# A change to a kernel

A Trainium2 kernel in raw Bass. Each change is traced through the code before it is run; then its result is given, and at the end why.

## The inputs

From the reference program:

~~~python
D_MODEL = 2048
BATCH = 1
SEQ = 512
DEPTH = 1
DEC_BATCH = 8
DEC_SEQ = 4
PAST_LEN = 2048
PAGE_SIZE = 128
A_HEADS = 16
A_HEAD_DIM = 64
A_WIDTH = A_HEADS * A_HEAD_DIM
DECAY_RANK = 64
ICLR_RANK = 64
A_COLS = 4 * A_WIDTH + DECAY_RANK + ICLR_RANK
GN_EPS = 64e-5
B_HEADS = 16
B_KV_HEADS = 4
B_GROUP = B_HEADS // B_KV_HEADS
B_HEAD_DIM = 64
B_WIDTH = B_HEADS * B_HEAD_DIM
B_KV_WIDTH = B_KV_HEADS * B_HEAD_DIM
B_COLS = 2 * B_WIDTH + 6 * B_KV_WIDTH + 3 * B_HEADS
CMP_BLOCK = 32
CMP_STRIDE = 16
SEL_BLOCK = 64
N_SELECT = 16
N_LOCAL = 2
WINDOW = 512
Q_BLOCK = 128
SEL_Q_BLOCK = 16
FORCED_SCORE = 1e4
ATTN_SCALE = B_HEAD_DIM ** -0.5
IN_COLS = A_COLS + B_COLS + 2 * D_MODEL
RMS_EPS = 1e-6
NEG = -1e30
kernel_name = 'hybrid_rwkv7_nsa_step'
~~~

The reference program's inputs, by name, type and shape:

~~~text
x_prompt: float32 [1, 512, 2048]
x_sample: float32 [8, 4, 2048]
cache_cmp_kv: float32 [1, 160, 128, 2, 4, 64]
cache_sel_kv: float32 [1, 160, 128, 2, 4, 64]
cache_win_kv: float32 [1, 8, 512, 2, 4, 64]
state_rwkv: float32 [1, 8, 16, 64, 64]
state_shift: float32 [1, 8, 4224]
page_table: int32 [8, 16]
norm_in: float32 [1, 2048]
w_in: float32 [1, 2048, 11952]
mu_shift: float32 [1, 4224]
w0: float32 [1, 1024]
w_up: float32 [1, 64, 1024]
a0: float32 [1, 1024]
a_up: float32 [1, 64, 1024]
k_k: float32 [1, 1024]
k_a: float32 [1, 1024]
r_k: float32 [1, 16, 64]
gn_w: float32 [1, 1024]
gn_b: float32 [1, 1024]
cmp_pos_k: float32 [1, 32, 64]
cmp_pos_v: float32 [1, 32, 64]
w_cmp_k: float32 [1, 64, 64]
w_cmp_v: float32 [1, 64, 64]
w_pa: float32 [1, 1024, 2048]
w_pb: float32 [1, 1024, 2048]
w_o: float32 [1, 2048, 2048]
norm_out: float32 [2048]
~~~

## The kernel

This version passes the check below. Parts that the changes do not touch are left out, as marked.

~~~python
from contextlib import ExitStack
import numpy as np
import concourse.bass as bass
from concourse import mybir
F32 = mybir.dt.float32
F32R = mybir.dt.float32r
I32 = mybir.dt.int32
ALU = mybir.AluOpType
ACT = mybir.ActivationFunctionType
AX = mybir.AxisListType
P = 128
D_MODEL = 2048
KD = D_MODEL // P
SEQ, DEC_B, DEC_T = 512, 8, 4
NS = DEC_B * DEC_T
NT = SEQ + NS
HALF = NT // 2
PAST, PAGE = 2048, 128
N_PAGES = PAST // PAGE
N_POOL = DEC_B * N_PAGES * 5 // 4
A_WIDTH, A_COLS = 1024, 4224
HD = 64
# ... lines 23 to 34 left out
def same_engine(eng, sem):
    count = [0]
    def link(ins):
        count[0] += 1
        ins.then_inc(sem, 1)
        eng.wait_ge(sem, count[0])
        return ins
    def restart():
        eng.sem_clear(sem)
        count[0] = 0
    link.restart = restart
    return link
# ... lines 47 to 49 left out
FRONT_CHUNKS, KEY_CHUNKS, PROMPT_CHUNKS = 45, 70, 82
# ... lines 51 to 62 left out
PIECES = 8
HALF_PIECES = 4
KH = KD // 2
N_RAW, N_SPLIT = 2, 3
class Shared:
# ... lines 68 to 76 left out
        self.W = Projection(nc, A, self, acc)
        self.stage_ended, self.n_ended = nc.alloc_semaphore("stage_ended"), 0
    def end(self, eng, sem, count):
        if sem is not None:
            eng.wait_ge(sem, count)
        eng.sem_inc(self.stage_ended, 1)
    def enter(self, eng):
        eng.wait_ge(self.stage_ended, 4 * self.n_ended)
        eng.wait_ge(*self.pe_end)
class Projection:
    def __init__(self, nc, A, T, acc):
        sem = nc.alloc_semaphore
        self.nc, self.A, self.T, self.acc = nc, A, T, acc
        self.w_in = [sem(f"w_in{j}") for j in range(N_RAW)]
        self.w_hi, self.w_lo, self.half_done, self.evac_done = (
            sem(n) for n in ("w_hi", "w_lo", "half_done", "evac_done"))
    def stage(self, first, last):
        self.h0, self.h1, self.s0, self.s1 = 2 * first, 2 * last, first, last
        self.h_ahead, self.h_load = (min(self.h1 + n, 2 * N_CHUNK) for n in (2, 2 + N_RAW))
        return self
    def load(self, sp, h):
# ... lines 98 to 106 left out
    def low(self, eng, h):
        eng.wait_ge(self.w_hi, h + 1)
        if h >= N_SPLIT:
            eng.wait_ge(self.half_done, h - N_SPLIT + 1)
        eng.tensor_tensor(self.T.Wl[h % N_SPLIT][:, :, :], self.T.raw[h % N_RAW][:, :, :],
                                     self.T.Wh[h % N_SPLIT][:, :, :].bitcast(F32), ALU.subtract).then_inc(self.w_lo, 1)
    def piece(self, pe, g):
        s, part = divmod(g, PIECES)
# ... lines 115 to 133 left out
CH = 64
# ... lines 135 to 137 left out
STRIDE = 16
# ... lines 139 to 178 left out
        for name, b0, nb, eng, gap in PAIR_JOBS:
# ... lines 180 to 185 left out
    for name, b0, nb, eng, gap in END_JOBS:
# ... lines 187 to 190 left out
    for k, (i, name, b0, nb, eng, _) in enumerate(jobs):
# ... lines 192 to 197 left out
def rwkv(nc, A, T, block):
    place, done_at, out_at, held, bank_of = job_tables()
    with ExitStack() as ctx:
        sb = lambda name, shape: ctx.enter_context(nc.sbuf_tensor(name, shape, F32))
        sem = nc.alloc_semaphore
        bank = ctx.enter_context(nc.psum_tensor("rbank", [P, 4, 512], F32))
        W, acc = T.W.stage(0, FRONT_CHUNKS), T.W.acc
# ... lines 205 to 227 left out
        kk, k2, kb, rk = (sb(n, [P, SEQ]) for n in ("kk", "k2", "kb", "rk"))
        rn, bonus, oc, sqk, osq, osd = kk, lora_in[:, 0:SEQ], kb, Ei, Ei, E0
        oT, gate = sb("oT", [P, SEQ]), sb("gate", [P, SEQ])
        tok6, tail = sb("tok6", [NS, 6, P]), sb("tail", [N_LAST, 4, P])
        S, Sd, S_nat = [sb(f"S{j}", [P, P]) for j in range(2)], sb("Sd", [P, P]), sb("S_nat", [P, P])
# ... lines 233 to 243 left out
        W.x_ready = xl_ready
# ... lines 245 to 252 left out
        gated, turned_ready, derived, first_u = (sem("r_" + n) for n in ("gated", "turned_ready", "derived", "first_u"))
# ... lines 254 to 280 left out
            def background(upto):
                while loads[0] < W.h_load and HALF_PIECES * (loads[0] - 4) <= upto:
                    W.load(sp, loads[0])
                    loads[0] += 1
# ... lines 285 to 296 left out
            def background(upto):
                while stores[0] < len(plain) and (plain[stores[0]] + 1) * PIECES <= upto:
                    n, s = stores[0], plain[stores[0]]
                    c = ORDER[s]
                    pool.wait_ge(W.evac_done, s + 1)
                    pool.dma_start(A["uT"][c * P:c * P + P, :], T.ub[n % 2][:, :]).then_inc(stored[n % 2], 16)
                    stores[0] += 1
# ... lines 304 to 348 left out
        def _(dve):
# ... lines 350 to 358 left out
            for k in range(KD + 1):
# ... lines 360 to 362 left out
                if k:
                    dve.wait_ge(xh_ready, k)
                    tt(xl[:, k - 1, :], xT[:, k - 1, :], xh[:, k - 1, :].bitcast(F32), ALU.subtract).then_inc(xl_ready, 1)
# ... lines 366 to 368 left out
            lows = [2]
            def background(upto):
                while lows[0] < W.h_ahead and HALF_PIECES * (lows[0] - 2) <= upto:
                    W.low(dve, lows[0])
                    lows[0] += 1
# ... lines 374 to 385 left out
            ts(par2[:, :, 0:4], par[:, :, MU:MU + 4], -1.0, 1.0, ALU.mult, ALU.add).then_inc(par_ready, 1)
# ... lines 387 to 389 left out
            def mix_pieces(p):
                def one(f):
                    dve.wait_ge(scaled, 1 + 4 * p + f + 1)
                    last = mix(in4[:, f, :], u4[:, f, :], par[:, p, MU + f:MU + f + 1], shift[:, p, f, :])
                    last.then_inc(mixed, 1)
                return [lambda f=f: one(f) for f in range(4)]
            def operand_pieces(i, p):
# ... lines 397 to 400 left out
                def shifted_sum():
                    tt(E0[:, :], cum[:, :], sw[:, 0:SEQ], ALU.subtract).then_inc(cum_ready, 1)
# ... lines 403 to 427 left out
                def scaled_kk():
                    tt(KR[:, :, 0, :], by(kk[:, :]), by(E0[:, :]), ALU.mult).then_inc(operands, 1)
# ... lines 430 to 439 left out
            def centered(i):
                dve.wait_ge(pe_jobs, done_at[i, "mean"])
                tt(oc[:, :], oT[:, :], bank[:, bank_of[i, "mean"], :], ALU.subtract).then_inc(ev_dve, 1)
            def normal_pieces(i):
# ... lines 444 to 454 left out
                def gate_it():
                    tt(oT[:, :], oc[:, :], gate[:, :], ALU.mult).then_inc(o_ready, 1)
                return [*[lambda q=q: inverse(q) for q in range(4)], scaled, shifted, gate_it]
            for i in range(8):
# ... lines 459 to 479 left out
                tt(m["ImD"][:, :, :], over(m_I), m["D"][:, :, :], ALU.subtract).then_inc(derived, 1)
                dve.wait_ge(pe_jobs, done_at[i, "DT2"])
                link(v.tensor_copy(m["DT2"][:, :, :], pb("DT2")))
                dve.sem_inc(ev_dve, 1)
                tt(m["IpDT2"][:, :, :], m["DT2"][:, :, :], over(m_I), ALU.add).then_inc(derived, 1)
                def g_quarter(q):
                    dve.wait_ge(pe_jobs, done_at[i, f"G{q}"])
                    src = bank[:, bank_of[i, f"G{q}"], :].rearrange("p (n c) -> p n c", c=P)
                    tt(G[:, q % 2, 4 * (q // 2):4 * (q // 2) + 4, :], src,
                       m_G[:, None, :].to_broadcast([P, 4, P]), ALU.mult).then_inc(ev_dve, 1)
# ... lines 490 to 494 left out
                dve.sem_inc(ev_dve, 1)
                tt(m["IpDT4"][:, :, :], m["DT4"][:, :, :], over(m_I), ALU.add).then_inc(derived, 1)
# ... lines 497 to 501 left out
                tt(m["IpD8"][:, :, :], pb("D8"), over(m_I), ALU.add).then_inc(ev_dve, 1)
# ... lines 503 to 506 left out
                dve.wait_ge(pe_jobs, done_at[i, "bonus"])
                tt(bonus, bank[:, bank_of[i, "bonus"], :], u4[:, V_, 0:SEQ], ALU.mult).then_inc(ev_dve, 1)
# ... lines 509 to 512 left out
                dve.sem_inc(ev_dve, 1)
                tt(m["ImET"][:, :, :], over(m_I), m["ET"][:, :, :], ALU.subtract).then_inc(derived, 1)
                dve.wait_ge(gate_ready, i + 1)
                tt(gate[:, :], gate[:, :], u4[:, G_, 0:SEQ], ALU.mult).then_inc(gated, 1)
                got("E2")
                tt(m["IpE2"][:, :, :], pb("E2"), over(m_I), ALU.add).then_inc(ev_dve, 1)
# ... lines 519 to 525 left out
                for n in range(NCH):
                    here, there = S[n % 2], S[(n + 1) % 2]
                    last_p = chunk_decay[:, n:n + 1]
                    if n:
# ... lines 530 to 532 left out
                        stt(out=UV[0:CH, n, :].rearrange("p (h i) -> p h i", h=2),
                            in0=bank[0:CH, bank_of[i, f"U{n}"], 0:P].rearrange("p (h i) -> p h i", h=2), scalar=-1.0,
                            in1=W2[:, :, n, :], op0=ALU.mult, op1=ALU.subtract).then_inc(ev_dve, 1)
# ... lines 536 to 541 left out
                    for h, hp in enumerate((slice(0, CH), slice(CH, P))):
                        dst, src = there[hp, h * CH:(h + 1) * CH], bank[hp, bank_of[i, f"S{n}"], 0:CH]
                        if n:
                            last = stt(out=dst, in0=src, scalar=last_p[hp], in1=Sd[hp, h * CH:(h + 1) * CH],
                                       op0=ALU.mult, op1=ALU.add)
                        else:
                            last = ts(dst, src, last_p[hp], None, ALU.mult)
                    last.then_inc(ev_dve, 1)
# ... lines 550 to 559 left out
        def _(act):
# ... lines 561 to 570 left out
            f(two(rs), acc[0][:, :, 0:HALF], ACT.Sqrt, bias=eps[:, 0:1], scale=1.0 / D_MODEL).then_inc(rs_ready, 1)
# ... lines 572 to 595 left out
            def background(upto):
                while True:
                    at_high = HALF_PIECES * (highs[0] - 2) if highs[0] < W.h_ahead else 1 << 20
                    at_evac = PIECES * (evacs[0] + 1) if evacs[0] < FRONT_CHUNKS else 1 << 20
                    if min(at_high, at_evac) > upto:
                        return
                    if at_evac <= at_high:
                        evacuate(evacs[0])
                        evacs[0] += 1
                    else:
                        W.high(act, highs[0])
                        highs[0] += 1
# ... lines 608 to 638 left out
            def head_sqrt(i, p):
                taken(act, (i, "knorm"))
                f(rn[:, :], rn[:, :], ACT.Sqrt).then_inc(knorm_sqrt, 1)
# ... lines 642 to 666 left out
            def deviation(i):
                out(i, "var", osd[:, :], None, ACT.Sqrt, bias=epsg[:, 0:1])
                act.wait_ge(ev_act, out_at[i, "var"][1])
                act.sem_inc(std_ready, 1)
# ... lines 671 to 675 left out
            for i in range(8):
# ... lines 677 to 704 left out
                f(gate[:, :], u4[:, G_, 0:SEQ], ACT.Sigmoid).then_inc(gate_ready, 1)
                if i < 7:
# ... lines 707 to 709 left out
                    act.wait_ge(gated, i + 1)
# ... lines 711 to 718 left out
                for h, name in enumerate(("W2a", "W2b")):
                    last = f(UV[0:CH, 0, h * CH:(h + 1) * CH], bank[0:CH, bank_of[i, name], 0:CH], ACT.Copy, scale=-1.0)
                last.then_inc(first_u, 1)
# ... lines 722 to 752 left out
            def background(upto):
                while pieces[0] < min(upto, FRONT_CHUNKS * PIECES):
                    W.piece(pe, pieces[0])
                    pieces[0] += 1
# ... lines 757 to 930 left out
def rest(nc, A, T, block):
# ... lines 932 to 935 left out
    with ExitStack() as ctx:
        sb = lambda name, shape: ctx.enter_context(nc.sbuf_tensor(name, shape, F32))
        ps = lambda name, shape: ctx.enter_context(nc.psum_tensor(name, shape, F32))
        sem = nc.alloc_semaphore
        tpf = [ps(f"b_tpf{i}", [P, 4, P]) for i in range(2)]
        tps, ps_c = ps("b_tps", [P, 512]), ps("b_ps_c", [P, 4, P])
        W = T.W.stage(FIRST, KEY_CHUNKS)
# ... lines 943 to 945 left out
        X = [sb(f"b_rows{j}", [P, N_PAGES, STRIDE, 32]) for j in range(2)]
# ... lines 947 to 960 left out
        enter = T.enter
# ... lines 962 to 1080 left out
        def _(dve):
# ... lines 1082 to 1095 left out
            def shifted(out, by_page):
# ... lines 1097 to 1100 left out
                last = out.shape[1] - 1
# ... lines 1102 to 1104 left out
                chained(v.tensor_copy(out[:, last, :, n - 1], c0[:, last, :, n - 1]))
                dve.wait_ge(chain, count[0])
            def sample_step(b, s):
                if s == 0:
                    if b == 0:
                        enter(dve)
                        dve.wait_ge(consts, 64)
                    dve.wait_ge(rows_in[b % 2], 16 * N_PAGES * (b // 2 + 1))
                weighted(s, pos_s, X[b % 2][:, :, s, :], lambda half: C[half][:, :].rearrange("p (q x) -> p q x", q=N_PAGES))
                if s == STRIDE - 1:
                    dve.wait_ge(chain, count[0])
                    dve.sem_inc(x_used, 1)
# ... lines 1117 to 1120 left out
                    dve.sem_inc(pooled_ready, 1)
            def prompt_step(k, s):
# ... lines 1123 to 1127 left out
                if s == STRIDE - 1:
                    shifted(pooled_p[:, None, 2 * k:2 * k + 2, :],
                            lambda c: c[:, None, 0:2 * N].rearrange("p q (g n) -> p q g n", g=2))
                    dve.sem_inc(prompt_ready, 1)
            for h in range(W.h0, W.h1):
                if h + 2 < W.h_ahead:
                    W.low(dve, h + 2)
                for (u, s), at in zip(STEPS, AT):
                    if at == h - W.h0:
# ... lines 1137 to 1140 left out
            T.end(dve, W.w_lo, W.h_ahead)
        @block.tensor
        def _(pe):
            mm = nc.tensor.matmul
            def transposes(s):
                f = s - FIRST
                pe.wait_ge(W.evac_done, s + 1)
                if f == 0:
                    enter(pe)
# ... lines 1150 to 1158 left out
            def product(b):
                n = place_of[b]
                if n:
                    pe.wait_ge(kv_ready, n)
                else:
                    pe.wait_ge(consts, 64)
                if b == DEC_B:
                    N = SEQ // STRIDE
                    pe.wait_ge(prompt_ready, 2)
                    for kp in range(2):
                        mm(ps_c[:, kp, 0:N], wbd[:, 0, :], pooled_p[:, kp, :], start=True, stop=True)
                    for kp in range(2, 4):
                        ins = mm(ps_c[0:N, kp, :], pooled_p[:, kp, :], wbd[:, 1, :], start=True, stop=True)
                else:
                    pe.wait_ge(pooled_ready, b + 1)
                    x, k, v = pooled[b % 2], slice(0, HD), slice(HD, P)
                    for g2, rows in enumerate((k, v)):
                        mm(ps_c[rows, 0:2, :], w_kv[k, :], x[k, g2:G_KV:2, :], start=True, stop=True)
                    for g in range(G_KV):
                        ins = mm(ps_c[:, 2 + g // 2, g % 2 * HD:(g % 2 + 1) * HD], x[v, g, :], w_kv[v, :],
                                 start=True, stop=True)
                ins.then_inc(proj_mm, 1)
            for h in range(W.h0, W.h1):
                s = h // 2
                for q in range(HALF_PIECES):
                    W.piece(pe, HALF_PIECES * h + q)
                    if h % 2 == 0 and q == 2 and s - 1 in KV:
                        transposes(s - 1)
                for b, at in PRODUCTS:
                    if h - W.h0 == at + 1:
                        product(b)
        T.n_ended, T.pe_end = 2, (W.half_done, W.h1)
def rwkv_samples(nc, A, ctx):
    sb = lambda name, shape: ctx.enter_context(nc.sbuf_tensor(name, shape, F32))
    sem = nc.alloc_semaphore
    X = sb("sx", [P, DEC_T, 6, HD])
    tab = sb("stab", [P, 5, HD])
    S, prod = (sb(n, [P, HD, HD]) for n in ("sS", "s_prod"))
    w, kraw, sq, kk, b, k2, rk, o, gate = (
        sb("s_" + n, [P, DEC_T, HD]) for n in ("w", "kraw", "sq", "kk", "b", "k2", "rk", "o", "gate"))
    oc = kraw
    ss, mean, var, bonus = (sb("s_" + n, [P, DEC_T]) for n in ("ss", "mean", "var", "bonus"))
    sa, eps = sb("s_sa", [P, HD]), sb("s_eps", [P, 1])
# ... lines 1202 to 1208 stand in the diff
    def load(eng):
        eng.dma_start(X[:, :, :, :], A["smp"].rearrange("h (b t) f -> (h b) (t f)", t=DEC_T)
                      .rearrange("p (t f d) -> p t f d", t=DEC_T, f=6)).then_inc(loaded, 16)
        eng.dma_start(tab[:, :, :], A["stab"]).then_inc(loaded, 16)
# ... lines 1213 to 1219 stand in the diff
                      o[:, :, :].rearrange("p t d -> p (t d)")).then_inc(sent, 16)
        eng.wait_ge(sent, 32)
    def act_before(act):
# ... lines 1223 to 1232 stand in the diff
    def pool_steps(pool, between):
# ... lines 1234 to 1240 stand in the diff
            between()
# ... lines 1242 to 1296 stand in the diff
    def dve_before(dve):
        link = same_engine(dve, chain)
        vv.memset(eps[:, :], GN_EPS)
        dve.wait_ge(loaded, 32)
        link(tt(kraw[:, :, :], k, over_t(0), ALU.mult))
        link(tt(sq[:, :, :], kraw[:, :, :], kraw[:, :, :], ALU.mult))
        link(red(ss[:, :], sq[:, :, :]))
        ts(ss[:, :], ss[:, :], 1e-24, None, ALU.max).then_inc(norm_in, 1)
# ... lines 1305 to 1321 stand in the diff
        link(red(mean[:, :], o[:, :, :]))
        link(ts(mean[:, :], mean[:, :], 1.0 / HD, None, ALU.mult))
        link(tt(oc[:, :, :], o[:, :, :], over_d(mean), ALU.subtract))
        link(tt(sq[:, :, :], oc[:, :, :], oc[:, :, :], ALU.mult))
        red(var[:, :], sq[:, :, :]).then_inc(var_in, 1)
        dve.wait_ge(act_done, 4)
        link(vv.reciprocal(var[:, :], var[:, :]))
        link(tt(oc[:, :, :], oc[:, :, :], over_d(var), ALU.mult))
        link(tt(oc[:, :, :], oc[:, :, :], over_t(3), ALU.mult))
# ... lines 1331 to 1348 stand in the diff
            order += [("S0", u + 1), ("S1", u + 1)]
        gaps[len(order)] = 2 * u
        order += [("T0", u), ("T1", u)]
        gaps[len(order)] = 2 * u + 1
        if w + 1 < len(ROWS) and t in (1, 3):
# ... lines 1354 to 1359 left out
    n, at = {"act": 0, "dve": 0}, START_PIECES
    for k, job in enumerate(order):
        if k in gaps:
            at = START_PIECES + (gaps[k] + 1) * rest // (2 * NU)
# ... lines 1364 to 1368 left out
def attend_prompt(nc, A, T, block):
    place, done_at, out_at, bank_of, held = prompt_jobs()
    with ExitStack() as ctx:
        sb = lambda name, shape: ctx.enter_context(nc.sbuf_tensor(name, shape, F32))
        sem = nc.alloc_semaphore
        bank = ctx.enter_context(nc.psum_tensor("a_bank", [P, 4, 512], F32))
        W = T.W.stage(KEY_CHUNKS, PROMPT_CHUNKS)
# ... lines 1376 to 1378 left out
        vv = [sb(f"a_v{j}", [P, 2, N_TILE, HD]) for j in range(2)]
# ... lines 1380 to 1382 left out
        S, PT = ([sb(f"a_{n}{j}", [P, 2, SEQ]) for j in range(2)] for n in ("S", "PT"))
        Sc, PTc = ([sb(f"a_{n}{j}", [P, N_TILE, N_CMP_PAD]) for j in range(2)] for n in ("Sc", "PTc"))
        mx, sums, inv, coef = (sb("a_" + n, [P, 4, 2]) for n in ("mx", "sums", "inv", "coef"))
        cmx, csum, cinv = (sb("a_" + n, [P, 2, N_TILE]) for n in ("cmx", "csum", "cinv"))
        part, tiny = [sb(f"a_part{j}", [P, HD]) for j in range(2)], sb("a_tiny", [P, 1])
        out = [sb(f"a_out{j}", [P, N_TILE, REP, HD]) for j in range(2)]
        row_in, keys_in, values_in = ([sem(f"a_{n}{j}") for j in range(2)] for n in ("row_in", "keys_in", "values_in"))
        gates_in, gates_ready, zeroed = sem("a_gates_in"), sem("a_gates_ready"), sem("a_zeroed")
        pe_jobs, ev_act, ev_dve = sem("a_pe_jobs"), sem("a_ev_act"), sem("a_ev_dve")
        exp_done, c_exp, inv_ready, cinv_ready, coef_ready = (
# ... lines 1393 to 1399 stand in the diff
        def keys(t):
            return (t + 1) * P
        def taken(eng, *jobs):
            for e, sem_ in (("act", ev_act), ("dve", ev_dve)):
                counts = [out_at[j][1] for j in jobs if j is not None and out_at[j][0] == e]
# ... lines 1405 to 1415 left out
        def _(sp):
# ... lines 1417 to 1422 left out
            def load_values(g):
                j = g % 2
                dma = lambda dst, src: sp.dma_start(dst, src).then_inc(values_in[j], 16)
                for k, col in enumerate((COL_S, COL_W)):
                    c = col + 2 * P - 48 * P + g * HD
                    dma(vv[j][:, k, :, :], A["u_tok"][:, :, c:c + HD])
# ... lines 1429 to 1436 left out
            enter(sp)
# ... lines 1438 to 1440 left out
            loads = [W.h0 + 4]
            def background(upto):
                while loads[0] < W.h_load and HALF_PIECES * (loads[0] - W.h0 - 4) <= upto:
                    W.load(sp, loads[0])
                    loads[0] += 1
            for w in range(len(ROWS)):
                last = N_TILE * w + N_TILE - 1
# ... lines 1448 to 1455 left out
                background(place["S1", last])
            background(PROMPT_PIECES)
            taken(sp, ("O", NU - 1))
            sp.dma_start(A["obN"][:, :, 3 * REP * HD:], out[1][:, :, :, :].rearrange("p t r d -> p t (r d)")).then_inc(sent, 16)
            store_samples(sp)
            sp.wait_ge(sent, 16 * G_KV)
            T.end(sp, None, 0)
        @block.gpsimd
        def _(pool):
            enter(pool)
            for j in range(2):
# ... lines 1467 to 1483 stand in the diff
                lows[0] += 1
            T.end(pool, W.w_lo, W.h_ahead)
        @block.scalar
        def _(act):
            f = nc.scalar.activation
            highs, evacs = [W.h0 + 2], [W.s0]
# ... lines 1490 to 1497 left out
            def background(upto):
                while True:
                    at_high = HALF_PIECES * (highs[0] - W.h0 - 2) if highs[0] < W.h_ahead else 1 << 20
                    at_evac = PIECES * (evacs[0] - W.s0 + 1) if evacs[0] < W.s1 else 1 << 20
                    if min(at_high, at_evac) > upto:
                        return
                    if at_evac <= at_high:
                        evacuate(evacs[0])
                        evacs[0] += 1
                    else:
                        W.high(act, highs[0])
                        highs[0] += 1
            def exps(u):
                w, t = divmod(u, N_TILE)
                for k in range(2):
                    background(place[f"S{k}", u])
                    taken(act, (f"S{k}", u))
                    f(S[u % 2][:, k, 0:keys(t)], S[u % 2][:, k, 0:keys(t)], ACT.Exp, scale=-1.0,
                      bias=mx[:, u % 4, k:k + 1], accum_out=sums[:, u % 4, k:k + 1]).then_inc(exp_done, 1)
# ... lines 1517 to 1528 left out
                    .then_inc(ev_act, 1)
            background(4)
            enter(act)
            load_row(act, 0)
# ... lines 1533 to 1543 stand in the diff
            act.wait_ge(tiny_set, 1)
            row_exps(0)
            exps(0)
            row_turned(0)
            for u in range(NU):
# ... lines 1549 to 1566 left out
            background(PROMPT_PIECES)
            samples_act_end(act)
# ... lines 1569 to 1572 left out
        def _(dve):
            v = nc.vector
            link = same_engine(dve, chain)
            def maxes(u):
                w, t = divmod(u, N_TILE)
                for k in range(2):
                    job = (f"S{k}", u)
                    dve.wait_ge(pe_jobs, done_at[job])
                    v.tensor_tensor_reduce(
                        out=S[u % 2][:, k, 0:keys(t)], in0=bank[:, bank_of[job], 0:keys(t)],
                        in1=bias[w % 2][:, SEQ - keys(t):SEQ], scale=-1.0, scalar=3e38,
                        op0=ALU.add, op1=ALU.min, accum_out=mx[:, u % 4, k:k + 1]).then_inc(ev_dve, 1)
            def row_maxes(w):
                dve.wait_ge(pe_jobs, done_at["C", w])
                for t in range(N_TILE):
                    last = v.tensor_tensor_reduce(
                        out=Sc[w % 2][:, t, :], in0=bank[:, bank_of["C", w], t * N_CMP_PAD:(t + 1) * N_CMP_PAD],
                        in1=cbias[w % 2][:, t, :], scale=-1.0, scalar=LOWEST,
                        op0=ALU.add, op1=ALU.min, accum_out=cmx[:, w % 2, t:t + 1])
                last.then_inc(ev_dve, 1)
# ... lines 1593 to 1595 left out
            def outs(u):
# ... lines 1597 to 1602 left out
                link(v.tensor_scalar(part[u % 2][:, :], o(0), inv[:, u % 4, 0:1], gates[:, t, 16 + w:17 + w],
                                     ALU.mult, ALU.mult))
                dve.wait_ge(coef_ready, u + 1)
                link(v.scalar_tensor_tensor(out=part[u % 2][:, :], in0=o(1), scalar=coef[:, u % 4, 0:1],
                                            in1=part[u % 2][:, :], op0=ALU.mult, op1=ALU.add))
                v.scalar_tensor_tensor(out=out[g % 2][:, t, r, :], in0=o(2), scalar=coef[:, u % 4, 1:2],
# ... lines 1609 to 1616 stand in the diff
            dve.wait_ge(gates_ready, 1)
            for u in range(NU):
# ... lines 1619 to 1626 stand in the diff
                v.tensor_copy(PT[u % 2][:, 1, 0:keys(t)], bank[:, bank_of["T1", u], 0:keys(t)]).then_inc(ev_dve, 1)
                if w + 1 < len(ROWS) and t == 1:
                    row_maxes(w + 1)
                if u:
                    outs(u - 1)
# ... lines 1632 to 1638 stand in the diff
        def _(pe):
            mm = nc.tensor.matmul
            pieces = [0]
            def background(upto):
                while pieces[0] < upto:
                    W.piece(pe, PIECES * W.s0 + pieces[0])
                    pieces[0] += 1
# ... lines 1646 to 1679 left out
            def values(u):
# ... lines 1681 to 1685 left out
                for k in range(2):
                    for n in range(t + 1):
                        mm(b[:, k * HD:(k + 1) * HD], PT[u % 2][:, k, n * P:(n + 1) * P], vv[w // REP % 2][:, k, n, :],
# ... lines 1689 to 1691 left out
            background(START_PIECES)
            enter(pe)
# ... lines 1694 to 1708 left out
            background(PROMPT_PIECES)
# ... lines 1710 to 1713 left out
SAMPLE_PIECES, SAMPLE_START, SAMPLE_END = PIECES * (N_CHUNK - PROMPT_CHUNKS), 40, 8
BANK_A, BANK_O = 2, 3
def sample_jobs():
# ... lines 1717 to 1727 left out
    place, done, out, bank, held, last = {}, {}, {}, {}, {}, {}
# ... lines 1729 to 1745 left out
def attend_samples(nc, A, T, block):
    order, place, done_at, out_at, bank_of, held = sample_jobs()
    W = T.W.stage(PROMPT_CHUNKS, N_CHUNK)
    with ExitStack() as ctx:
        sb = lambda name, shape: ctx.enter_context(nc.sbuf_tensor(name, shape, F32))
        sem = nc.alloc_semaphore
# ... lines 1752 to 1757 left out
        bias, S = sb("d_bias", [P, S_END]), sb("d_S", [P, S_WNEW])
# ... lines 1759 to 1767 left out
        sums, den, coef = sb("d_sums", [P, 7]), sb("d_den", [P, 2]), sb("d_coef", [P, 2])
# ... lines 1769 to 1783 left out
        enter = T.enter
# ... lines 1785 to 1851 left out
        def _(act):
# ... lines 1853 to 1862 left out
            def background(upto):
                while True:
                    at_load = HALF_PIECES * (loads[0] - W.h0 - 4) + 2 if loads[0] < W.h_load else 1 << 20
                    at_high = HALF_PIECES * (highs[0] - W.h0 - 2) if highs[0] < W.h_ahead else 1 << 20
                    at_evac = PIECES * (evacs[0] - W.s0 + 1) if evacs[0] < W.s1 else 1 << 20
                    if min(at_load, at_high, at_evac) > upto:
                        return
                    if at_load <= min(at_high, at_evac):
                        W.load(act, loads[0])
                        loads[0] += 1
                    elif at_evac <= at_high:
                        evacuate(evacs[0])
                        evacs[0] += 1
                    else:
                        W.high(act, highs[0])
                        highs[0] += 1
# ... lines 1879 to 1895 left out
            def store(bp):
# ... lines 1897 to 1899 left out
            enter(act)
# ... lines 1901 to 1913 left out
            for g2 in range(2):
                rows = slice(g2 * HD, (g2 + 1) * HD)
                for gp in range(2):
                    ins = f(q[rows, :, gp, g2 * 16:(g2 + 1) * 16].rearrange("p b (t r) -> p b t r", r=REP),
                            q_raw[rows, gp, :, :].rearrange("p r (b t) -> p b t r", t=DEC_T), ACT.Copy)
# ... lines 1919 to 1924 left out
            for bp in range(N_BP):
                background(place["W", bp])
                act.wait_ge(w_max, bp + 1)
                f(S[:, S_WIN:S_SEL], S[:, S_WIN:S_SEL], ACT.Exp, scale=-1.0, bias=wmn[:, 2:3], accum_out=sums[:, 5:6])
                f(Sn[bp % 2][:, 0, :], Sn[bp % 2][:, 0, :], ACT.Exp, scale=-1.0, bias=wmn[:, 2:3], accum_out=sums[:, 6:7])\
# ... lines 1930 to 1934 left out
                if bp:
                    store(bp - 1)
# ... lines 1937 to 1940 left out
                f(Sn[bp % 2][:, 1, :], Sn[bp % 2][:, 1, :], ACT.Exp, scale=-1.0, bias=smn[:, 0:1], accum_out=sums[:, 4:5])\
                    .then_inc(n_exp, 1)
                for n in range(4):
                    tile = S[:, S_SEL + 512 * n:S_SEL + 512 * (n + 1)]
                    f(tile, tile, ACT.Exp, scale=-1.0, bias=smn[:, 0:1], accum_out=sums[:, n:n + 1]).then_inc(s_exp, 1)
                if bp:
                    act.wait_ge(pe_jobs, done_at["Pn", bp - 1])
                out(("Tn", bp), PTn[:, :, :], bank[0:DEC_T, bank_of["Tn", bp], 0:2 * P].rearrange("p (k n) -> p k n", k=2))
# ... lines 1949 to 1951 left out
            store(N_BP - 1)
# ... lines 1953 to 1957 left out
        def _(dve):
            v = nc.vector
            tt, ts, stt, ttr = v.tensor_tensor, v.tensor_scalar, v.scalar_tensor_tensor, v.tensor_tensor_reduce
            link = same_engine(dve, chain)
            lows = [W.h0 + 2]
            def background(upto):
                while lows[0] < W.h_ahead and HALF_PIECES * (lows[0] - W.h0 - 2) <= upto:
                    W.low(dve, lows[0])
                    lows[0] += 1
# ... lines 1967 to 1970 left out
            def lowest(out, a, b, into):
                return ttr(out=out, in0=a, in1=b, scale=-1.0, scalar=3e38, op0=ALU.add, op1=ALU.min, accum_out=into)
            def small(bp):
                b = got(("sm", bp))
                lowest(Sc[:, :], b[:, 0:P], bias[:, S_CMP:S_END], cmn[:, 0:1])
                lowest(Sn[bp % 2][:, 0, :], b[:, P:P + DEC_T], bias[:, S_WNEW:S_SNEW], wnew_mn[bp % 2][:, 0:1])
                tt(Sn[bp % 2][:, 1, :], b[:, P + DEC_T:P + 2 * DEC_T], bias[:, S_SNEW:S_CMP], ALU.add).then_inc(ev_dve, 1)
# ... lines 1978 to 1981 left out
            def select(bp):
# ... lines 1983 to 1985 left out
                link(tt(score[:, :], score[:, :], selc[:, 1, :], ALU.add))
                si = score[:, None, :].to_broadcast([P, N_SEL, N_SEL])
                sj = score[:, :, None].to_broadcast([P, N_SEL, N_SEL])
                link(tt(above[:, :, :], si, sj, ALU.is_equal))
                link(tt(above[:, :, :], above[:, :, :], lower[:, :, :], ALU.mult))
                link(v.reduce_sum(tied[:, :], above[:, :, :], axis=AX.X))
                link(tt(above[:, :, :], si, sj, ALU.is_gt))
                link(v.reduce_sum(rank[:, :], above[:, :, :], axis=AX.X))
                link(tt(rank[:, :], rank[:, :], tied[:, :], ALU.add))
                link(ts(mb[:, :], rank[:, :], N_SELECT - 0.5, NEG, ALU.is_gt, ALU.mult))
            background(4)
            enter(dve)
            v.memset(q[:, :, :, :], 0.0).then_inc(zeroed, 1)
            background(SAMPLE_START)
            dve.wait_ge(gates_spread, 1)
            link(tt(row_gates, bank[:, BANK_A, 0:4 * N_GATE].rearrange("p (x h) -> p x h", h=16),
                    own_head[:, None, :].to_broadcast([P, 12, 16]), ALU.mult))
            link(v.reduce_sum(gates[:, :, :].rearrange("p b c -> p (b c)"), row_gates, axis=AX.X))
            dve.sem_inc(gates_set, 1)
# ... lines 2005 to 2009 left out
            for bp in range(N_BP):
# ... lines 2011 to 2013 left out
                for n in range(4):
                    a = S_SEL + 512 * n
                    tt(S[:, a:a + 512], got((f"K{n}", bp)), bias[:, a:a + 512], ALU.add).then_inc(ev_dve, 1)
# ... lines 2017 to 2022 left out
                lowest(tiles, tiles, mb[:, 0:N_SEL - 1, None].to_broadcast([P, N_SEL - 1, SEL_BLOCK]), smn[:, 0:1])
                link(lowest(Sn[bp % 2][:, 1, :], Sn[bp % 2][:, 1, :], mb[:, N_SEL - 1:N_SEL].to_broadcast([P, DEC_T]), smn[:, 1:2]))
# ... lines 2025 to 2033 left out
                v.reduce_sum(den[:, 0:1], sums[:, 0:5], axis=AX.X)
                link(tt(den[:, 1:2], sums[:, 5:6], sums[:, 6:7], ALU.add))
# ... lines 2036 to 2040 left out
                link(stt(out=flat, in0=b[:, P:2 * P], scalar=coef[:, 1:2], in1=flat, op0=ALU.mult, op1=ALU.add))
                stt(out=flat, in0=b[:, 2 * P:3 * P], scalar=gates[:, bp, 0:1], in1=flat, op0=ALU.mult, op1=ALU.add)\
# ... lines 2043 to 2047 left out
                stt(out=o[bp % 2][:, :], in0=acc[:, 1, :], scalar=gmask[:, 1:2], in1=o[bp % 2][:, :], op0=ALU.mult, op1=ALU.add)\
# ... lines 2049 to 2052 left out
        def _(pe):
            mm = nc.tensor.matmul
            pieces = [0]
            def background(upto):
                while pieces[0] < upto:
                    W.piece(pe, PIECES * W.s0 + pieces[0])
                    pieces[0] += 1
# ... lines 2060 to 2062 left out
            def small(b, bp):
                pe.wait_ge(kc_in, 32 * (bp + 1))
                for b2, gp in PAIRS:
                    at = 2 * bp + b2
                    mm(b[rows(b2, gp), 0:P], q[:, at, gp, :], kC[:, b2, gp, :], start=True, stop=True)
                    for k in range(2):
                        c = P + k * DEC_T
                        ins = mm(b[rows(b2, gp), c:c + DEC_T], q[:, at, gp, :], kN[:, k, gp, at * DEC_T:(at + 1) * DEC_T],
# ... lines 2071 to 2163 left out
def merge_and_out(nc, A):
    with ExitStack() as ctx:
        sb = lambda name, shape, dt=F32: ctx.enter_context(nc.sbuf_tensor(name, shape, dt))
        sem = nc.alloc_semaphore
        o_lo = sb("m_o_lo", [P, KD, NT], F32R)
        w = [sb(f"m_w{j}", [P, KD, P]) for j in range(2)]
        w_hi, w_lo = ([sb(f"m_w_{n}{j}", [P, KD, P], F32R) for j in range(2)] for n in ("hi", "lo"))
        gates = [sb(f"m_gates{j}", [P, 2, NT]) for j in range(2)]
        prod = sb("m_prod", [P, 2, NT])
# ... lines 2173 to 2196 left out
        chain, settled, ones_set, gated = sem("m_chain"), sem("m_settled"), sem("m_ones_set"), sem("m_gated")
# ... lines 2198 to 2242 left out
        def _(act):
# ... lines 2244 to 2265 left out
            with act.Fori(0, 8) as i:
                for j in range(2):
                    c = i * 2 + j
                    act.wait_ge(gates_in[j], i * 16 + 16)
                    f(gates[j][:, :, :], gates[j][:, :, :], ACT.Sigmoid).then_inc(gated, 1)
# ... lines 2271 to 2289 left out
            f(two(prod[:, 0, :]), sum_sq[:, :, 0:HALF], ACT.Sqrt, bias=eps[:, 0:1], scale=1.0 / D_MODEL).then_inc(rooted, 1)
        @block.vector
        def _(dve):
# ... lines 2293 to 2295 left out
            dve.sem_inc(multiplied, 2)
# ... lines 2297 to 2321 left out
            with dve.Fori(0, 8) as i:
                for j in range(2):
# ... lines 2324 to 2326 left out
                    dve.wait_ge(gated, c + 1)
# ... lines 2328 to 2331 left out
                    v.tensor_tensor(prod[:, 0, :], prod[:, 0, :], prod[:, 1, :], ALU.add).then_inc(m_sum, 1)
                    dve.wait_ge(m_hi_done, c + 1)
                    one = lambda t: t[:, bass.ds(c, 1), :].rearrange("p a n -> p (a n)")
                    v.tensor_tensor(one(m_lo), prod[:, 0, :], one(m_hi).bitcast(F32), ALU.subtract).then_inc(m_lo_done, 1)
                    dve.wait_ge(m_lo_done, c + 1)
            def add_residual(c, j):
# ... lines 2338 to 2341 left out
                v.tensor_tensor(two(dst), ps[j][0][:, :, 0:HALF], two(xr[:, j, :]), ALU.add).then_inc(added, 1)
# ... lines 2343 to 2358 left out
        def _(pe):
            mm = nc.tensor.matmul
            pe.sem_inc(mm_done, 1)
            pe.sem_inc(summed, 2)
# ... lines 2363 to 2374 left out
            def product(out, j, tiles, x_hi, x_lo):
                parts = ((w_hi[j], x_hi), (w_hi[j], x_lo), (w_lo[j], x_hi))
                for k in tiles:
                    for n, (a, x) in enumerate(parts):
                        for half in range(2):
                            ins = mm(out[:, half, 0:HALF], a[:, k, :], x[:, k, half * HALF:(half + 1) * HALF],
                                     start=(k == tiles[0] and n == 0), stop=(k == tiles[-1] and n == 2))
                return ins
            with pe.Fori(0, 8) as i:
                for j in range(2):
# ... lines 2385 to 2387 left out
                    pe.sem_inc(settled, 1)
                    product(ps[j][0], j, range(KW), o_hi, o_lo)
                    product(ps[j][1], j, range(KW, KD), o_hi, o_lo).then_inc(mm_done, 1)
            pe.wait_ge(m_lo_done, N_OUT)
            pe.wait_ge(ones_set, 1)
            def square_sum(n, j):
                pe.wait_ge(squared, n + 1)
                pe.sem_inc(settled, 1)
# ... lines 2396 to 2399 left out
            def y_chunk(c, j):
# ... lines 2401 to 2405 left out
                pe.sem_inc(settled, 1)
                product(ps[j][0], j, range(KD), m_hi, m_lo).then_inc(mm_done, 1)
# ... lines 2408 to 2418 left out
        before = nc.snapshot_sems()
# ... lines 2420 to 2558 left out
~~~

## The check

Each version is built for the chip and then run in the instruction-level simulator with its race detector on. The run must end, and the outputs must be finite and agree with the reference within bounds. A version can fail by a data race, a semaphore race, a deadlock, NaN or inf, wrong values, a read of memory that it has not written, or a refusal by the build. The simulator fills memory that was never written with NaN and refuses most reads of bytes that still belong to an earlier tile.

## Change 1, to the kernel above

~~~diff
--- before.py
+++ after.py
@@ -1202,7 +1202,8 @@
     loaded, chain, act_done, ready = sem("s_loaded"), sem("s_chain"), sem("s_act_done"), sem("s_ready_in")
     norm_in, var_in, pool_chain, stepped = sem("s_norm_in"), sem("s_var_in"), sem("s_pool_chain"), sem("s_stepped")
     o_done, sent, state_in = sem("s_o_done"), sem("s_sent"), sem("s_state_in")
-    low_chain, low_stepped = sem("s_low_chain"), sem("s_low_stepped")
+    last_dim = lambda t, i: t[:, i, None, :].to_broadcast([P, HD, HD])
+    over_j = lambda t: t[:, :, None].to_broadcast([P, HD, HD])
     over_d = lambda t: t[:, :, None].to_broadcast([P, DEC_T, HD])
     over_t = lambda k: tab[:, None, k, :].to_broadcast([P, DEC_T, HD])
     r, k, v, g, sw, a = (X[:, :, f, :] for f in range(6))
@@ -1213,7 +1214,6 @@
         eng.dma_start(S[:, :, :], A["state"]).then_inc(state_in, 16)
     def store(eng):
         eng.wait_ge(stepped, 1)
-        eng.wait_ge(low_stepped, 1)
         eng.dma_start(A["s_rwkv"], S[:, :, :]).then_inc(sent, 16)
         eng.wait_ge(o_done, 1)
         eng.dma_start(A["oS"].rearrange("h n d -> (h n d)").rearrange("(p n) -> p n", p=P),
@@ -1223,10 +1223,9 @@
         f = nc.scalar.activation
         act.wait_ge(loaded, 32)
         f(w[:, :, :], sw, ACT.Exp, scale=DECAY_SCALE).then_inc(act_done, 1)
+        act.wait_ge(norm_in, 1)
+        f(ss[:, :], ss[:, :], ACT.Sqrt).then_inc(act_done, 1)
         f(gate[:, :, :], g, ACT.Sigmoid).then_inc(act_done, 1)
-    def act_root(act):
-        act.wait_ge(norm_in, 1)
-        nc.scalar.activation(ss[:, :], ss[:, :], ACT.Sqrt).then_inc(act_done, 1)
     def act_after(act):
         act.wait_ge(var_in, 1)
         nc.scalar.activation(var[:, :], var[:, :], ACT.Sqrt, bias=eps[:, 0:1], scale=1.0 / HD).then_inc(act_done, 1)
@@ -1234,7 +1233,7 @@
         tt = nc.gpsimd.tensor_tensor
         chained = same_engine(pool, pool_chain)
         pool.wait_ge(ready, 1)
-        pool.wait_ge(act_done, 2)
+        pool.wait_ge(act_done, 1)
         pool.wait_ge(state_in, 16)
         def link(ins):
             chained(ins)
@@ -1242,55 +1241,24 @@
         def row_sums(out):
             n = HD // 2
             while n > 1:
-                link(tt(top(prod)[:, :, 0:n], top(prod)[:, :, 0:n], top(prod)[:, :, n:2 * n], ALU.add))
+                link(tt(prod[:, :, 0:n], prod[:, :, 0:n], prod[:, :, n:2 * n], ALU.add))
                 n //= 2
-            return tt(out, top(prod)[:, :, 0], top(prod)[:, :, 1], ALU.add)
-        top = lambda x: x[:, 0:N_TOP, :]
-        across = lambda x, i: x[:, i, None, :].to_broadcast([P, N_TOP, HD])
-        down = lambda x: x[:, 0:N_TOP, None].to_broadcast([P, N_TOP, HD])
+            return tt(out, prod[:, :, 0], prod[:, :, 1], ALU.add)
         for t in range(DEC_T):
-            link(tt(top(prod), top(S), across(kk, t), ALU.mult))
-            tt(top(S), top(S), across(w, t), ALU.mult)
-            link(row_sums(sa[:, 0:N_TOP]))
-            link(tt(top(prod), down(v[:, t, :]), across(k2, t), ALU.mult))
-            link(tt(top(S), top(S), top(prod), ALU.add))
-            link(tt(top(prod), down(sa), across(b, t), ALU.mult))
-            link(tt(top(S), top(S), top(prod), ALU.subtract))
-            link(tt(top(prod), top(S), across(X[:, t], 0), ALU.mult))
-            last = row_sums(o[:, t, 0:N_TOP])
+            link(tt(prod[:, :, :], S[:, :, :], last_dim(kk, t), ALU.mult))
+            tt(S[:, :, :], S[:, :, :], last_dim(w, t), ALU.mult)
+            link(row_sums(sa[:, :]))
+            if t == 0:
+                pool.wait_ge(ready, 2)
+            link(tt(prod[:, :, :], over_j(v[:, t, :]), last_dim(k2, t), ALU.mult))
+            link(tt(S[:, :, :], S[:, :, :], prod[:, :, :], ALU.add))
+            link(tt(prod[:, :, :], over_j(sa), last_dim(b, t), ALU.mult))
+            link(tt(S[:, :, :], S[:, :, :], prod[:, :, :], ALU.subtract))
+            link(tt(prod[:, :, :], S[:, :, :], last_dim(X[:, t], 0), ALU.mult))
+            last = row_sums(o[:, t, :])
             if t < DEC_T - 1:
                 link(last)
         last.then_inc(stepped, 1)
-    def dve_steps(dve):
-        link = same_engine(dve, low_chain)
-        n = HD - N_TOP
-        low = lambda x: x[:, N_TOP:HD, :]
-        across = lambda x, i: x[:, i, None, :].to_broadcast([P, n, HD])
-        down = lambda x: x[:, N_TOP:HD, None].to_broadcast([P, n, HD])
-        def product(t):
-            if t == 0:
-                dve.wait_ge(state_in, 16)
-            link(vv.tensor_tensor(low(prod), low(S), across(kk, t), ALU.mult))
-        def decayed(t):
-            link(vv.tensor_tensor(low(S), low(S), across(w, t), ALU.mult))
-        def sums(t):
-            link(vv.reduce_sum(sa[:, N_TOP:HD], low(prod), axis=AX.X))
-        def new_part(t):
-            link(vv.tensor_tensor(low(prod), down(v[:, t, :]), across(k2, t), ALU.mult))
-        def with_new(t):
-            link(vv.tensor_tensor(low(S), low(S), low(prod), ALU.add))
-        def old_part(t):
-            link(vv.tensor_tensor(low(prod), down(sa), across(b, t), ALU.mult))
-        def without_old(t):
-            link(vv.tensor_tensor(low(S), low(S), low(prod), ALU.subtract))
-        def read(t):
-            link(vv.tensor_tensor(low(prod), low(S), across(X[:, t], 0), ALU.mult))
-        def read_sums(t):
-            link(vv.reduce_sum(o[:, t, N_TOP:HD], low(prod), axis=AX.X))
-            if t == DEC_T - 1:
-                dve.sem_inc(low_stepped, 1)
-        return [lambda part=part, t=t: part(t) for t in range(DEC_T)
-                for part in (product, decayed, sums, new_part, with_new, old_part, without_old, read, read_sums)]
     vv = nc.vector
     tt, ts, stt = vv.tensor_tensor, vv.tensor_scalar, vv.scalar_tensor_tensor
     red = lambda out, x: vv.reduce_sum(out, x, axis=AX.X)
@@ -1305,17 +1273,21 @@
         link(ts(k2[:, :, :], a, 1.0, None, ALU.subtract))
         link(tt(k2[:, :, :], k2[:, :, :], over_t(1), ALU.mult))
         link(stt(out=k2[:, :, :], in0=k2[:, :, :], scalar=1.0, in1=k, op0=ALU.add, op1=ALU.mult))
-        dve.wait_ge(act_done, 3)
+        dve.wait_ge(act_done, 2)
         link(vv.reciprocal(ss[:, :], ss[:, :]))
         link(tt(kk[:, :, :], kraw[:, :, :], over_d(ss), ALU.mult))
+        dve.sem_inc(ready, 1)
         link(tt(b[:, :, :], kk[:, :, :], a, ALU.mult))
-        link(tt(rk[:, :, :], r, k2[:, :, :], ALU.mult))
-        link(tt(rk[:, :, :], rk[:, :, :], over_t(2), ALU.mult))
-        link(red(bonus[:, :], rk[:, :, :]))
-        link(tt(rk[:, :, :], v, over_d(bonus), ALU.mult))
-        link(tt(gate[:, :, :], gate[:, :, :], g, ALU.mult))
         dve.sem_inc(ready, 1)
-        link.restart()
+        def gated():
+            dve.wait_ge(act_done, 3)
+            link(tt(gate[:, :, :], gate[:, :, :], g, ALU.mult))
+        return [lambda: link(tt(rk[:, :, :], r, k2[:, :, :], ALU.mult)),
+                lambda: link(tt(rk[:, :, :], rk[:, :, :], over_t(2), ALU.mult)),
+                lambda: link(red(bonus[:, :], rk[:, :, :])),
+                lambda: link(tt(rk[:, :, :], v, over_d(bonus), ALU.mult)),
+                gated,
+                link.restart]
     def dve_after(dve):
         link = same_engine(dve, chain)
         dve.wait_ge(stepped, 1)
@@ -1331,18 +1303,18 @@
         link(tt(oc[:, :, :], oc[:, :, :], over_t(4), ALU.add))
         link(tt(oc[:, :, :], oc[:, :, :], rk[:, :, :], ALU.add))
         tt(o[:, :, :], oc[:, :, :], gate[:, :, :], ALU.mult).then_inc(o_done, 1)
-    return load, store, act_before, act_root, act_after, pool_steps, dve_before, dve_after, dve_steps, o_done
+    return load, store, act_before, act_after, pool_steps, dve_before, dve_after, o_done
 N_TILE = SEQ // P
 REP = 4
 N_CMP_PAD = 32
 ROWS = [(g, r) for g in range(G_KV) for r in range(REP)]
 NU = len(ROWS) * N_TILE
-PROMPT_PIECES, START_PIECES = PIECES * (PROMPT_CHUNKS - KEY_CHUNKS), 32
-POOL_STEPS, N_TOP = 72, 56
+PROMPT_PIECES, START_PIECES, END_PIECES = PIECES * (PROMPT_CHUNKS - KEY_CHUNKS), 16, 12
+POOL_STEPS = 72
 LOWEST = 1e20
 def prompt_jobs():
     order, gaps = [("C", 0), ("S0", 0), ("S1", 0), ("CT", 0)], {}
-    rest = PROMPT_PIECES - START_PIECES
+    rest = PROMPT_PIECES - START_PIECES - END_PIECES
     for u in range(NU):
         w, t = divmod(u, N_TILE)
         if u + 1 < NU:
@@ -1393,7 +1365,7 @@
             sem("a_" + n) for n in ("exp_done", "c_exp", "inv_ready", "cinv_ready", "coef_ready"))
         tiny_set, csum_ready = sem("a_tiny_set"), sem("a_csum_ready")
         chain, sent, stored = sem("a_chain"), sem("a_sent"), [sem(f"a_stored{j}") for j in range(2)]
-        load_samples, store_samples, samples_act, samples_root, samples_act_end, samples_steps, samples_dve, samples_dve_end, samples_low, samples_ended = \
+        load_samples, store_samples, samples_act, samples_act_end, samples_steps, samples_dve, samples_dve_end, samples_ended = \
             rwkv_samples(nc, A, ctx)
         enter = T.enter
         N_ROW_IN, N_KEYS_IN, N_VALUES_IN = 4, 3, 2 + N_TILE
@@ -1467,17 +1439,15 @@
                 ins = nc.gpsimd.memset(vc[j][:, :, :], 0.0)
             ins.then_inc(zeroed, 1)
             lows, steps = [W.h0 + 2], [0]
-            FIRST_LOWS = START_PIECES // HALF_PIECES
-            LOWS = W.h_ahead - W.h0 - 2 - FIRST_LOWS
+            LOWS = W.h_ahead - W.h0 - 2 - END_PIECES // HALF_PIECES - 2
             def between():
                 steps[0] += 1
-                while lows[0] < W.h_ahead and (lows[0] - W.h0 - 3 - FIRST_LOWS) * POOL_STEPS <= steps[0] * LOWS:
+                while lows[0] < W.h_ahead and (lows[0] - W.h0 - 4) * POOL_STEPS <= steps[0] * LOWS:
                     W.low(pool, lows[0])
                     lows[0] += 1
             load_samples(pool)
-            while lows[0] < W.h0 + 2 + FIRST_LOWS:
-                W.low(pool, lows[0])
-                lows[0] += 1
+            W.low(pool, lows[0])
+            lows[0] += 1
             samples_steps(pool, between)
             while lows[0] < W.h_ahead:
                 W.low(pool, lows[0])
@@ -1533,11 +1503,8 @@
             c = COL_GATE - 48 * P
             act.dma_start(gates[:, :, :], A["u_tok"][:, :, c:c + N_GATE]).then_inc(gates_in, 16)
             load_row(act, 1)
+            samples_act(act)
             background(8)
-            samples_act(act)
-            background(12)
-            samples_root(act)
-            background(START_PIECES)
             act.wait_ge(gates_in, 16)
             f(gates[:, :, :], gates[:, :, :], ACT.Sigmoid).then_inc(gates_ready, 1)
             act.wait_ge(gates_ready, 1)
@@ -1609,8 +1576,7 @@
                                        in1=part[u % 2][:, :], op0=ALU.mult, op1=ALU.add).then_inc(ev_dve, 1)
             enter(dve)
             v.memset(tiny[:, :], 1e-30).then_inc(tiny_set, 1)
-            samples_dve(dve)
-            state_rows = samples_low(dve)
+            samples_rest = samples_dve(dve)
             row_maxes(0)
             maxes(0)
             row_inverse(0)
@@ -1619,8 +1585,8 @@
                 w, t = divmod(u, N_TILE)
                 if u + 1 < NU:
                     maxes(u + 1)
-                if u >= 4 and state_rows:
-                    state_rows.pop(0)()
+                if u >= 8 and samples_rest:
+                    samples_rest.pop(0)()
                 dve.wait_ge(exp_done, 2 * u + 2)
                 v.reciprocal(inv[:, u % 4, :], sums[:, u % 4, :]).then_inc(inv_ready, 1)
                 dve.wait_ge(pe_jobs, done_at["T1", u])
@@ -1632,7 +1598,6 @@
                 if w + 1 < len(ROWS) and t == 3:
                     row_inverse(w + 1)
             outs(NU - 1)
-            assert not state_rows
             samples_dve_end(dve)
             T.end(dve, samples_ended, 1)
         @block.tensor
~~~

### Trace

1. Hunks in order.
 - Semaphores `low_chain`, `low_stepped` go; lambdas `last_dim`, `over_j` arrive.
 - `store` loses its wait on `low_stepped`.
 - `act_before` becomes Exp, wait `norm_in`, Sqrt, Sigmoid; `act_root` goes.
 - `pool_steps` waits `act_done` 1 instead of 2, handles all 64 rows of `S`, `prod`, `sa`, `o`, and waits `ready` 2 at t=0. `dve_steps` goes.
 - `dve_before` waits `act_done` 2, increments `ready` twice, and returns six closures (`rk`, `rk`, `bonus`, `rk`, `gate`, restart).
 - The returned tuple shrinks. START_PIECES 32→16, END_PIECES=12, `rest` changes.
 - Pool low schedule, ACT prologue, DVE calls and pops change; the assert goes.

2. Tuple. The return lists load, store, act_before, act_after, pool_steps, dve_before, dve_after, o_done: eight. The unpacking has eight names in the same order. No printed line still uses `state_rows`, `samples_root`, `N_TOP` or `FIRST_LOWS`.

3. Counts on `act_done`. ScalarE increments in queue order: Exp 1, Sqrt 2, Sigmoid 3, final Sqrt 4. Pool needs only `w`, written by Exp, so 1 suffices. VectorE reads `ss` after 2, which is Sqrt. `gated` reads `gate` after 3. `dve_after` waits 4 for `var`. Each wait names the right producer.

4. Can Pool read an operand before VectorE has written it?
 - First product: `tt(prod, S, last_dim(kk, t))` needs `kk`. The first `dve.sem_inc(ready, 1)` follows `link(tt(kk...))`, whose link waits for its own completion. `S` comes through `state_in` 16.
 - `k2` is written by linked instructions before `kk`, and Pool reads it after `ready` 2 anyway.
 - `b` is written after `ready` 1, linked, then `ready` 2. Pool's first read of `b` follows `pool.wait_ge(ready, 2)`.
 - `v` and r in `X`: the `ready` increment sits behind VectorE's `loaded` 32 wait, so the DMA has landed.

5. Do the postponed closures touch what Pool uses? They write `rk`, `bonus`, `gate`. Pool writes `prod`, `S`, `sa`, `o`, and reads `kk`, `w`, `k2`, `b`, `X`. The common bytes `k2` and `X` are only read by both. Sigmoid writes `gate` while nobody reads it until `act_done` 3. The sets are disjoint.

6. Pool chain, t=0. The product is linked. The decay `tt(S, S, w)` is unlinked, but the product that read `S` was awaited. `row_sums` does n=32,16,8,4,2, five linked adds on `prod`, then the sixth into `sa`, linked. Does the unlinked decay finish before `tt(S, S, prod)`? The Trainium skill's GPSIMD page says each core serves its own 16 partitions of every instruction and starts the next once its share is finished. Both instructions use the same partitions, hence the same cores, and six awaited instructions lie between them. The wait on `ready` only delays further.
 t=3: the last sum carries `stepped`. The last write of `S` was awaited by its link, and `o[:, 0..2]` were linked, so `store` and `dve_after` see complete data with `stepped` alone. VectorE no longer writes part of either, so dropping the `low_stepped` wait loses no producer.

7. Shapes. `last_dim(kk, t)` gives [P,1,64] broadcast to [P,64,64]. `last_dim(X[:, t], 0)` starts from [P,6,64] and gives the same. `over_j(sa)` takes [P,64] to [P,64,1] broadcast. `prod[:, :, 0]` is [P,64], matching `sa[:, :]` and `o[:, t, :]`. All operands are SBUF fp32, which Pool may read. Allocation does not grow.

8. Chain restart. `dve_before` leaves `s_chain` running; `dve_after` begins a new count at 0. Is the clear executed in between? Pops occur at u≥8: u=8,9,10,11 for the `rk` and `bonus` steps, 12 for `gated`, 13 for `link.restart`. NU is 64, so the clear runs well before `dve_after`. The preceding link has waited for the full count, on the same queue, so no increment is outstanding. The attention `link` uses `a_chain`, another semaphore. Without the assert the list still empties.

9. Startup deadlock? ACT: `background(4)` does high 142 and high 143 (h0=140). High 143 plausibly needs half 140, which the previous stage prepared, since its `h_ahead` is 142. Then ACT enters and `samples_act` waits `loaded` 32 and `norm_in`. Pool issues `load_samples` before its first low. VectorE, after `enter`, computes `norm_in` without needing ACT. ACT then gives Sqrt, and VectorE gives `ready`. No cycle.
 Pool's low 142 needs `w_hi` 143 and `half_done` 140: both available before `samples_act`.

10. Low schedule. h_ahead=166, so LOWS=166-140-2-3-2=19. The test is (h-144)*72 ≤ 19*steps. Step 1: h=143 gives -72, h=144 gives 0, and 145 fails (72>19), passing at step 4 (76). Steps per t are 1+5+1+5+5+1=18; less the last, 71. At 71: 1349, so h=162 (1296) is taken and 163 (1368) is not. The trailing `while` does 163, 164, 165. Each is issued once and in order.
 Low 143 at step 1 sits behind `ready`; PE's half 143 only waits for that. Low 144 needs `w_hi` 145: high 144 falls at piece 8, in `background(8)` directly after `samples_act`. Its evacuation of chunk 70 comes at 8 also and needs halves 140, 141, already possible.

11. Middle and end. Low h needs `half_done` h-2, i.e. 4*(h-142) pieces, and high h, which ACT places at 4*(h-142) too. PE at position p needs lows only up to half 139+p/4, whose high lies at p-12. Pool waits on no attention job, so no loop closes. Step 10 placed 143 after `ready`; PE's 16 opening pieces need 142 and 143 and no attention result, consistent.

12. Job places. rest=96-16-12=68; the last gap gives 16+128*68/128=84, within 96. `background(PROMPT_PIECES)` on PE, ACT and SP covers the remaining 12. SP loads h when 4*(h-144) ≤ upto, eight pieces ahead of ACT's need. A row spans 8 gaps, 4.25 pieces against 4 before, so the lead absorbs it. SP's row waits are left out; for w=0 the old schedule needed loads 144 to 147 before any job, so that row cannot wait for one.
 `row_exps(0)` on ACT: its place is about 16, where evacuation 71 and high 146 need only the 16 pieces PE completes first.

13. End. ACT finishes its background before `samples_act_end`; VectorE's `dve_after` waits `stepped`, which Pool reaches independently, then `act_done` 4. SP waits `o_done`. This terminates.

14. Weighing. No fault was found. The riskiest access is Pool's read of `b`, now written after Pool has started; `pool.wait_ge(ready, 2)` closes it. The remaining risk lies in unseen SP and job-table lines under the new piece positions. The forecast is that the version passes.

Verdict before the run: it passes the check (chance of passing: 92 in 100).

### Result

The version failed with a semaphore race.

~~~text
SemaphoreRace: DVE (I-27098) increments semaphore 103:w_lo from 166 to 167 and is not ordered after SP (I-17934)'s wait for it >= 166, which can be met by Pool (I-18175) (incremented it to 166) and also by this update: on hardware the wait may pass after either.
~~~

## Trying a fix

SP waits for `w_lo` 166, likely in its load of half 167; Pool's `low` of half 165 supplies that count. VectorE's `low` of half 166, issued by the next stage's `background(4)` before `enter(dve)`, makes it 167. VectorE's last direct wait on Pool before that is `stepped`. Formerly, at step 71, (165-151)*72 = 1008 <= 71*16 = 1136, so Pool issued half 165 before `stepped`. The new `LOWS = ... - END_PIECES // HALF_PIECES - 2` is 19 and leaves 163 to 165 behind `stepped`; `o_done` is VectorE's own increment. A repair must order VectorE's first new increment after Pool's last, or after each wait that counts Pool's last. A wait at VectorE's stage end does this and keeps the late lows; restoring `LOWS` would undo them. No other printed handover of `w_lo` has this gap.

~~~diff
--- before.py
+++ after.py
@@ -1600,4 +1600,5 @@
             outs(NU - 1)
             samples_dve_end(dve)
+            dve.wait_ge(W.w_lo, W.h_ahead)
             T.end(dve, samples_ended, 1)
         @block.tensor
~~~

VectorE waits for `w_lo` 166 before it can raise it to 167, so its update follows every increment that SP's wait counts. The new risk is a deadlock: Pool's half 165 needs `w_hi` 166 and `half_done` 163, which ScalarE and TensorE reach in `background(PROMPT_PIECES)` after VectorE's final evacuation work, without its stage end. A second ordering fault in left-out lines remains possible but unlikely. Chance of passing: 91 in 100.

The patched version passed the check.

The run confirms that waiting for `w_lo` 166 at VectorE's stage end cures the fault; the patched version was not run on a chip. It gives up VectorE starting half 166 before Pool ends half 165. A wait for `w_lo` 166 before the sample stage's `background(4)` would also serve. The forecast's "after VectorE's final evacuation work" is not shown: no printed line makes the closing pieces follow that work. That SP's wait is load 167's rests on left-out lines.

## Why change 1 failed

The rule: when a wait asks for at least a count, an increment that it did not count is safe if it is ordered after the wait or after the increments that the wait counted. VectorE's was ordered after neither: `low` of half 166 waits only for `w_hi` 167 and `half_done` 164.

Before the change Pool issued its last low at step 63 of 71, so `stepped` carried the order.

A chip could be harmed: the counter does not record whose low finished, so VectorE's increment could stand in for Pool's low 165 and, if the wait is load 167's, free `raw[1]` while Pool reads it. Not run.

The trace in hindsight. Step 10 held the clue and dropped it: "The trailing `while` does 163, 164, 165. Each is issued once and in order." It checked order within Pool only and never asked who increments `w_lo` next, nor that these lows had moved behind `stepped`. Its count that leaves them to the trailing loop holds.

Step 13 followed the end of the stage only for termination. No step visited `attend_samples`, where `background(4)` is printed before `enter(dve)`, with `lows = [W.h0 + 2]`. Putting that beside `T.end(dve, samples_ended, 1)`, which asks nothing of `w_lo`, shows the gap that the patched version closes.

Step 6 accepted that `stepped` alone suffices. That holds for `S` and `o`, but in the first kernel `stepped` also carried Pool's order for low 165. Step 6 also says that six awaited instructions lie between the decay of `S` and the next write of `S`; there are seven, the six of the row sums and the `k2` product, which does not change its conclusion.

To carry over. When a change moves a stage's last increments of a shared counter past a signal that another engine awaits, find who increments that counter next and whether that increment is still ordered after them, or else after each wait that counts them.
